# A change to a kernel

A Trainium2 kernel in raw Bass for eight cores. Each change is traced through the code before it is run; then its result is given, and at the end why.

## The reference

~~~python
import jax, jax.numpy as jnp
from jax import lax
import numpy as np
D_MODEL = 1024
BATCH = 2
SEQ = 8192
DEPTH = 2
D_MIX = D_MODEL
D_GMLP = D_MIX // 2
D_CONV = D_MIX - D_GMLP
GMLP_HEADS = 4
GMLP_HEAD_DIM = D_GMLP // GMLP_HEADS
CHUNK = 128
CONV_WIDTH = 31
CONV_GROUPS = 4
D_IN = 2 * D_GMLP + 2 * D_CONV
N_EXPERTS = 16
N_EXPERT_GROUPS = 4
EXPERTS_PER_GROUP = N_EXPERTS // N_EXPERT_GROUPS
TOP_K = 2
D_EXPERT = D_MODEL // 2
DEEPNORM_ALPHA = (2.0 * DEPTH) ** 0.25
DEEPNORM_BETA = (8.0 * DEPTH) ** -0.25
LN_EPS = 1e-5
kernel_name = "hybrid_gmlp_conformer_grouped_moe_deepnorm"
def _normalize(x):
    xf = x.astype(jnp.float32)
    mu = jnp.mean(xf, axis=-1, keepdims=True)
    var = jnp.mean(jnp.square(xf - mu), axis=-1, keepdims=True)
    return (xf - mu) * lax.rsqrt(var + LN_EPS)
def layer_norm(x, g, b):
    y = _normalize(x) * g.astype(jnp.float32) + b.astype(jnp.float32)
    return y.astype(x.dtype)
def gmlp_spatial_gating(u, v, v_ln_g, v_ln_b, w_s, b_s):
    B, S, _ = v.shape
    n_chunks = S // CHUNK
    vh = _normalize(v.reshape(B, S, GMLP_HEADS, GMLP_HEAD_DIM))
    vh = vh * v_ln_g.reshape(GMLP_HEADS, GMLP_HEAD_DIM).astype(jnp.float32) \
        + v_ln_b.reshape(GMLP_HEADS, GMLP_HEAD_DIM).astype(jnp.float32)
    vh = vh.astype(v.dtype).reshape(B, n_chunks, CHUNK, GMLP_HEADS, GMLP_HEAD_DIM)
    causal = jnp.tril(jnp.ones((CHUNK, CHUNK), dtype=bool))
    w = jnp.where(causal[None], w_s, jnp.zeros_like(w_s)).astype(v.dtype)
    mixed = jnp.einsum('hij,bnjhd->bnihd', w, vh) \
        + b_s.T.astype(v.dtype)[None, None, :, :, None]
    return u * mixed.reshape(B, S, D_GMLP)
def conformer_conv(a, g, conv_w, conv_b, gn_g, gn_b):
    h = a * jax.nn.sigmoid(g)
    B, S, C = h.shape
    h = lax.conv_general_dilated(
        h, conv_w[:, None, :].astype(h.dtype), window_strides=(1,),
        padding=[(CONV_WIDTH - 1, 0)], dimension_numbers=('NWC', 'WIO', 'NWC'),
        feature_group_count=C) + conv_b.astype(h.dtype)
    hn = _normalize(h.reshape(B, S, CONV_GROUPS, C // CONV_GROUPS)).reshape(B, S, C)
    hn = (hn * gn_g.astype(jnp.float32) + gn_b.astype(jnp.float32)).astype(h.dtype)
    return jax.nn.silu(hn)
def hybrid_mixer(x, w_in, b_in, v_ln_g, v_ln_b, w_s, b_s, conv_w, conv_b, gn_g, gn_b,
                 w_out, b_out):
    z = jnp.einsum('bsd,df->bsf', x, w_in) + b_in
    u, v, a, g = jnp.split(z, [D_GMLP, 2 * D_GMLP, 2 * D_GMLP + D_CONV], axis=-1)
    y_a = gmlp_spatial_gating(jax.nn.gelu(u), jax.nn.gelu(v), v_ln_g, v_ln_b, w_s, b_s)
    y_b = conformer_conv(a, g, conv_w, conv_b, gn_g, gn_b)
    y = jnp.concatenate([y_a, y_b], axis=-1)
    return jnp.einsum('bsf,fd->bsd', y, w_out) + b_out
def grouped_moe(x, w_router, router_bias, w_gate, w_up, w_down):
    B, S, D = x.shape
    t = x.reshape(B * S, D)
    T = t.shape[0]
    logits = t.astype(jnp.float32) @ w_router.astype(jnp.float32)
    scores = jax.nn.softmax(logits, axis=-1)
    sel = (scores + router_bias.astype(jnp.float32)).reshape(T, N_EXPERT_GROUPS, EXPERTS_PER_GROUP)
    group_score = lax.top_k(sel, TOP_K)[0].sum(-1)
    group = jnp.argmax(group_score, axis=-1)
    in_group = jnp.take_along_axis(sel, group[:, None, None], axis=1)[:, 0]
    _, local = lax.top_k(in_group, TOP_K)
    expert = group[:, None] * EXPERTS_PER_GROUP + local
    gate = jnp.take_along_axis(scores, expert, axis=-1)
    gate = gate / jnp.sum(gate, axis=-1, keepdims=True)
    combine = jnp.einsum('tk,tke->te', gate,
                         jax.nn.one_hot(expert, N_EXPERTS, dtype=jnp.float32)).astype(x.dtype)
    h = jax.nn.silu(jnp.einsum('td,edf->tef', t, w_gate)) * jnp.einsum('td,edf->tef', t, w_up)
    h = h * combine[:, :, None]
    out = jnp.einsum('tef,efd->td', h, w_down)
    return out.reshape(B, S, D)
def setup_inputs(seed: int = 0) -> dict:
    key = jax.random.key(seed)
    ks = jax.random.split(key, 24)
    f32 = jnp.float32
    def nrm(k, shape, scale):
        return jax.random.normal(k, shape, f32) * scale
    return {
        "x": jax.random.normal(ks[0], (BATCH, SEQ, D_MODEL), f32),
        "w_in": nrm(ks[1], (DEPTH, D_MODEL, D_IN), D_MODEL ** -0.5),
        "b_in": nrm(ks[2], (DEPTH, D_IN), 0.02),
        "v_ln_g": 1.0 + nrm(ks[3], (DEPTH, D_GMLP), 0.05),
        "v_ln_b": nrm(ks[4], (DEPTH, D_GMLP), 0.02),
        "w_spatial": nrm(ks[5], (DEPTH, GMLP_HEADS, CHUNK, CHUNK), CHUNK ** -0.5),
        "b_spatial": 1.0 + nrm(ks[6], (DEPTH, GMLP_HEADS, CHUNK), 0.1),
        "conv_w": nrm(ks[7], (DEPTH, CONV_WIDTH, D_CONV), CONV_WIDTH ** -0.5),
        "conv_b": nrm(ks[8], (DEPTH, D_CONV), 0.02),
        "gn_g": 1.0 + nrm(ks[9], (DEPTH, D_CONV), 0.05),
        "gn_b": nrm(ks[10], (DEPTH, D_CONV), 0.02),
        "w_out": nrm(ks[11], (DEPTH, D_MIX, D_MODEL), DEEPNORM_BETA * D_MIX ** -0.5),
        "b_out": nrm(ks[12], (DEPTH, D_MODEL), 0.02),
        "ln1_g": 1.0 + nrm(ks[13], (DEPTH, D_MODEL), 0.05),
        "ln1_b": nrm(ks[14], (DEPTH, D_MODEL), 0.02),
        "w_router": nrm(ks[15], (D_MODEL, N_EXPERTS), D_MODEL ** -0.5),
        "router_bias": nrm(ks[16], (N_EXPERTS,), 0.01),
        "w_gate": nrm(ks[17], (DEPTH, N_EXPERTS, D_MODEL, D_EXPERT), D_MODEL ** -0.5),
        "w_up": nrm(ks[18], (DEPTH, N_EXPERTS, D_MODEL, D_EXPERT), D_MODEL ** -0.5),
        "w_down": nrm(ks[19], (DEPTH, N_EXPERTS, D_EXPERT, D_MODEL), DEEPNORM_BETA * D_EXPERT ** -0.5),
        "ln2_g": 1.0 + nrm(ks[20], (DEPTH, D_MODEL), 0.05),
        "ln2_b": nrm(ks[21], (DEPTH, D_MODEL), 0.02),
    }
def reference(x, w_in, b_in, v_ln_g, v_ln_b, w_spatial, b_spatial, conv_w, conv_b, gn_g, gn_b,
              w_out, b_out, ln1_g, ln1_b, w_router, router_bias, w_gate, w_up, w_down,
              ln2_g, ln2_b):
    for l in range(DEPTH):
        mix = hybrid_mixer(x, w_in[l], b_in[l], v_ln_g[l], v_ln_b[l], w_spatial[l], b_spatial[l],
                           conv_w[l], conv_b[l], gn_g[l], gn_b[l], w_out[l], b_out[l])
        x = layer_norm(DEEPNORM_ALPHA * x + mix, ln1_g[l], ln1_b[l])
        ffn = grouped_moe(x, w_router, router_bias, w_gate[l], w_up[l], w_down[l])
        x = layer_norm(DEEPNORM_ALPHA * x + ffn, ln2_g[l], ln2_b[l])
    return x
~~~

## The kernel

This version passes the check below. Parts that the changes do not touch are left out, as marked.

~~~python
import numpy as np
import concourse.bass as bass
import concourse.mybir as mybir
from concourse.bass_utils import run_bass_kernel_spmd
from contextlib import ExitStack
F32 = mybir.dt.float32
BF16 = mybir.dt.bfloat16
AF = mybir.ActivationFunctionType
ALU = mybir.AluOpType
AX = mybir.AxisListType
D = 1024
DEPTH = 2
NT = 17
TOK = NT * 128
NE = 16
ALPHA = (2.0 * DEPTH) ** 0.25
EPS = 1e-5
CW = 31
CAP = 384
NSLOT = NE * CAP
BIG = 65536.0
NCORES = 8
I32 = mybir.dt.int32
DT_SIZE = {F32: 4, BF16: 2, I32: 4}
CELL = 256
class Op:
    __slots__ = ("eng", "fn", "deps", "dma", "idx", "sig", "sigval", "sem", "semval", "noinst", "t1", "group")
class Sched:
# ... lines 29 to 37 left out
        self.last = None
# ... lines 39 to 41 left out
    def _cells(self, ap):
# ... lines 43 to 45 left out
        row = 1
# ... lines 47 to 81 left out
    def add(self, eng, fn, reads=(), writes=(), dma=False, extra_deps=(), dur=0.1, nbytes=0, group=None):
        op = Op()
        op.eng, op.fn, op.dma, op.sig = eng, fn, dma, False
        op.noinst = False
        op.group = group
# ... lines 87 to 119 left out
        op.idx = len(self.ops[eng])
# ... lines 121 to 148 left out
        self.last = op
# ... lines 150 to 157 left out
    def tails(self):
        out = []
        for eng in self.ENGS:
# ... lines 161 to 163 left out
            last = {}
            for o in self.ops[eng]:
                if o.dma:
                    last[o.sem] = o
# ... lines 168 to 175 left out
                sems[("dma", q, i)] = es.enter_context(nc.semaphore("%sd_%s%d" % (self.prefix, q, i)))
# ... lines 177 to 194 left out
                e.wait_ge(self.sems[("dma",) + d.sem], d.semval)
# ... lines 196 to 205 left out
                            key, val = ("dma",) + d.sem, d.semval
# ... lines 207 to 212 left out
                        key = ("dma",) + op.sem
# ... lines 214 to 224 left out
                        ins.then_inc(sems[("dma",) + op.sem], 16)
# ... lines 226 to 228 left out
class Arena:
    def __init__(self, ap_f32, words):
        self.base = ap_f32
        self.words = words
        self.off = 0
    def reset(self, off=0):
        self.off = off
    def alloc(self, shape, dtype):
        n = 1
        for s in shape[1:]:
            n *= s
        nbytes = n * DT_SIZE[dtype]
        nbytes = (nbytes + CELL - 1) // CELL * CELL
        w = nbytes // 4
        assert self.off + w <= self.words, ("arena overflow", self.off, w, self.words)
        v = self.base[0:shape[0], self.off:self.off + w]
        self.off += w
        if dtype != F32:
            v = v.bitcast(dtype)
        v = v[:, 0:n]
        if len(shape) == 2:
            return v
        names = "abcdefg"[: len(shape) - 1]
        pat = "p (" + " ".join(names) + ") -> p " + " ".join(names)
        kw = {names[i]: shape[i + 1] for i in range(len(names) - 1)}
        return v.rearrange(pat, **kw)
class Run:
# ... lines 256 to 258 left out
        self.now = 0.0
    def spawn(self, gen, t=None):
        self.ths.append([self.now if t is None else t, gen, None])
    def go(self):
        while self.ths:
# ... lines 264 to 281 left out
            if y is None:
                if self.S.last is not None:
                    best[0] = max(best[0], self.S.last.t1)
# ... lines 285 to 288 left out
class Ring:
    def __init__(self, items):
        self.items = [[0.0, x] for x in items]
    def poll(self):
        return min(t for (t, _) in self.items) if self.items else None
    def get(self):
        yield self.poll
        while not self.items:
            yield self.poll
        it = min(self.items, key=lambda q: q[0])
        self.items.remove(it)
        return it[1]
# ... lines 301 to 307 stand in the diff
ORDER = tuple((q % 4) * 4 + q // 4 for q in range(16))
NJ = CAP // 128
NSEG = NSLOT // 128
def build_program():
    nc = bass.Bass("TRN2", target_bir_lowering=False, dynamic_dma_scratch_size=8192)
    xd = nc.dram_tensor("xd", [NSLOT, D], BF16).ap()
    gd = [nc.dram_tensor("gd%d" % l, [NSLOT, 2], F32).ap() for l in range(DEPTH)]
    wst = [[nc.dram_tensor("wst%d_%d" % (l, u), [128, 4096], BF16).ap() for u in range(3 * len(STAGED))] for l in range(DEPTH)]
    x1d = nc.dram_tensor("x1d", [TOK, D], F32).ap()
# ... lines 317 to 320 left out
    x_d = din("x", (TOK, D))
    hm_d = din("hm", (128, 1))
    w_in_d = din("w_in", (DEPTH, 4, 128, 4096))
    b_in_d = din("b_in", (DEPTH, 2048))
    vg_d = din("v_ln_g", (DEPTH, 512))
    vb_d = din("v_ln_b", (DEPTH, 512))
    wsp_d = din("w_spatial", (DEPTH, 4, 128, 128))
    bsp_d = din("b_spatial", (DEPTH, 4, 128))
    cw_d = din("conv_w", (DEPTH, CW, 512))
    cb_d = din("conv_b", (DEPTH, 512))
    gg_d = din("gn_g", (DEPTH, 512))
    gb_d = din("gn_b", (DEPTH, 512))
    w_out_d = din("w_out", (DEPTH, 2, 128, 4096))
    b_out_d = din("b_out", (DEPTH, D))
    l1g_d = din("ln1_g", (DEPTH, D))
    l1b_d = din("ln1_b", (DEPTH, D))
    wr_d = din("w_router", (D, NE))
    rb_d = din("router_bias", (NE,))
    wg_d = din("w_gate", (DEPTH, NE, 128, 4096))
    wu_d = din("w_up", (DEPTH, NE, 128, 4096))
    wd_d = din("w_down", (DEPTH, NE, 128, 4096))
    l2g_d = din("ln2_g", (DEPTH, D))
    l2b_d = din("ln2_b", (DEPTH, D))
# ... lines 344 to 350 stand in the diff
        def sb(name, shape, dt):
            return es.enter_context(nc.sbuf_tensor(name, list(shape), dt))
        ident = sb("ident", (128, 128), F32)
        identb = sb("identb", (128, 128), BF16)
        cmat = sb("cmat", (128, 128), F32)
        odiv = sb("odiv", (128, 128), BF16)
        utri = sb("utri", (128, 128), BF16)
        onesb = sb("onesb", (128, 128), BF16)
        ones_row = sb("ones_row", (1, 128), F32)
        epst = sb("epst", (128, 1), F32)
        mhalf = sb("mhalf", (128, 8), F32)
        ec1 = sb("ec1", (128, NE), F32)
        pri = sb("pri", (128, 4), F32)
        pm01 = sb("pm01", (128, 1), F32)
        pmbig = sb("pmbig", (128, 1), F32)
        wr = sb("wr", (128, 8, NE), F32)
        rb_bc = sb("rb_bc", (128, NE), F32)
        hm = sb("hm_sb", (128, 1), F32)
# ... lines 369 to 378 stand in the diff
        vq = Ring([(sb("vst%d" % q, (128, 4, 6), F32), sb("vmv%d" % q, (128, 4, 2), F32), sb("vr%d" % q, (128, 4), F32))
                   for q in range(2)])
        gseg = sb("gseg", (NSEG, 128, 2), F32)
        gcol = sb("gcol", (128, NSEG), F32)
        tcol = sb("tcol", (128, NSEG), I32)
        pidx = sb("pidx", (128, 1), F32)
        lnp = sb("lnp", (128, 4 * D), F32)
        stA = sb("stA", (128, 128), F32)
# ... lines 387 to 398 stand in the diff
        units = [A.alloc((128, 4096), BF16) for _ in range(NU)]
        moe0 = A.off
        def unit3(u, k):
            return units[u].rearrange("p (k f) -> p k f", k=k)
        wi = [unit3(2, 8), unit3(3, 8), unit3(1, 8), unit3(0, 8)]
        wo = [unit3(9, 8), unit3(10, 8)]
        A.reset(4 * UNIT // 4)
        xTb = [A.alloc((128, 8, NB), BF16) for _ in range(2)]
        dk_flat = A.alloc((128, 4 * 4096), BF16)
        Dk = [dk_flat[:, cc * CW * 128:(cc + 1) * CW * 128].rearrange("p (k c) -> p k c", c=128) for cc in range(4)]
        A.reset(11 * UNIT // 4)
        guT = [A.alloc((128, 4, NB), BF16) for _ in range(1)]
        hbufs = [A.alloc((128, 4, 30 + NB), BF16) for _ in range(2)]
        yT = [A.alloc((128, 8, NB), BF16) for _ in range(2)]
        sgR = Ring([A.alloc((128, NB), F32) for _ in range(2)])
        gvR = Ring([A.alloc((128, 512), F32) for _ in range(2)])
        nbR = Ring([A.alloc((128, 512), BF16) for _ in range(3)])
        sqR = Ring([A.alloc((128, 2, NB), BF16) for _ in range(2)])
        sdR = Ring([A.alloc((128, 2, NB), F32) for _ in range(2)])
        tbR = Ring([A.alloc((128, 2, NB), F32) for _ in range(1)])
# ... lines 419 to 425 stand in the diff
        xgR = Ring([A.alloc((128, 8, CAP), BF16) for _ in range(2)])
        hTR = Ring([A.alloc((128, 4, CAP), BF16) for _ in range(2)])
        sbR = Ring([A.alloc((128, CAP), F32) for _ in range(2)])
        yoR = Ring([A.alloc((128, D), F32) for _ in range(4)])
        xiR = Ring([A.alloc((128, D), BF16) for _ in range(6)])
# ... lines 431 to 438 left out
        def mm(out, lhsT, rhs, start, stop, tp=None):
            d = max(0.06, ncols(rhs) * 0.00047 * (4 if rhs.dtype == F32 else 1))
            if tp is None:
                return S.add("pe", lambda e: e.matmul(out, lhsT, rhs, start=start, stop=stop),
                             reads=[lhsT, rhs], writes=[out], dur=d)
            return S.add("pe", lambda e: e.matmul(out, lhsT, rhs, start=start, stop=stop, tile_position=tp),
                         reads=[lhsT, rhs], writes=[out], dur=d)
# ... lines 446 to 450 left out
        def act(out, in_, func, bias=None, scale=None):
            kw = {}
            if bias is not None:
                kw["bias"] = bias
            if scale is not None:
                kw["scale"] = scale
            d = 0.24 + ncols(out) / 1200.0
            st = SETS.get(func)
            if st is not None and st != tset[0]:
                tset[0] = st
                d += 1.3
            return S.add("act", lambda e: e.activation(out=out, in_=in_, func=func, **kw),
                         reads=[in_, bias, scale], writes=[out], dur=d)
# ... lines 464 to 468 left out
        def tsc(eng, out, in0, s1, s2, op0, op1=None):
            d = vdur(eng, out, False)
            if op1 is None:
                return S.add(eng, lambda e: e.tensor_scalar(out=out, in0=in0, scalar1=s1, scalar2=None, op0=op0),
                             reads=[in0, s1], writes=[out], dur=d)
            return S.add(eng, lambda e: e.tensor_scalar(out=out, in0=in0, scalar1=s1, scalar2=s2, op0=op0, op1=op1),
                         reads=[in0, s1, s2], writes=[out], dur=d)
# ... lines 476 to 478 left out
        def tt(eng, out, in0, in1, op):
            return S.add(eng, lambda e: e.tensor_tensor(out=out, in0=in0, in1=in1, op=op),
                         reads=[in0, in1], writes=[out], dur=vdur(eng, out, True))
        def cp(eng, out, in_):
            if eng == "act":
                return act(out, in_, AF.Copy)
            return S.add(eng, lambda e: e.tensor_copy(out=out, in_=in_), reads=[in_], writes=[out],
                         dur=vdur(eng, out, False))
# ... lines 487 to 494 left out
        def dma(q, out, in_, after=(), nbytes=0, group=None):
            return S.add(q, lambda e: e.dma_start(out=out, in_=in_), reads=[in_], writes=[out], dma=True,
                         extra_deps=after, dur=0.6 if q == "pool" else 0.3, nbytes=nbytes, group=group)
        def memset(eng, ap, val):
            return S.add(eng, lambda e: e.memset(ap, val), writes=[ap], dur=0.2)
# ... lines 500 to 514 left out
        cp("dve", identb[:, :], ident[:, :])
        tsc("dve", cmat[:, :], ident[:, :], 1.0 / 128.0, None, ALU.subtract)
        memset("dve", odiv[:, :], 1.0 / 128.0)
        memset("dve", ones_row[:, :], 1.0)
        memset("dve", epst[:, :], EPS)
        memset("dve", mhalf[:, :], -0.5)
# ... lines 521 to 527 stand in the diff
        asel(pm01[:, :], [[0, 1]], -96, 1)
        tsc("dve", pmbig[:, :], pm01[:, :], -BIG, BIG, ALU.mult, ALU.add)
        for j in range(NE):
            memset("dve", ec1[:, j:j + 1], j * CAP + 1.0 + BIG)
        for j in range(4):
# ... lines 533 to 539 stand in the diff
            e.reg_mov(bound[0], NSLOT - 1)
            bound[1] = e.alloc_register("token_bound")
            e.reg_mov(bound[1], TOK - 1)
        S.add("pool", set_bound)
        S.ops["pool"][-1].noinst = True
        F = {}
        def T1():
            return S.last.t1 if S.last is not None else RUN.now
        def W(key):
            return lambda: F.get(key)
        def done(key):
            F[key] = T1()
# ... lines 552 to 559 stand in the diff
            bcb = sA.alloc((128, 512), F32)
            bs_row = sA.alloc((1, 4, 128), F32)
            pc = P["pcol"]
            q = "act" if l == 0 else "sp"
            for (r0, src) in ((0, b_in_d), (16, cb_d), (20, gg_d), (24, gb_d), (28, vg_d)):
                n = 16 if r0 == 0 else 4
                dma(q, stA[r0:r0 + n, :], src[l].rearrange("(r p) -> r p", p=128), nbytes=8192, group=("stA", l))
            dma(q, stB[0:124, :], cw_d[l].rearrange("k (c p) -> (k c) p", p=128), nbytes=65536)
# ... lines 568 to 573 stand in the diff
            tr(ps[:, bk, 0:32], stA[0:32, :], ident[0:32, 0:32])
            tr(ps[:, bk, 128:252], stB[0:124, :], ident[0:124, 0:124])
            yield
            cp("dve", pc[:, 0:32], ps[:, bk, 0:32])
            cp("dve", P["cwc"][:, :], ps[:, bk, 128:252])
            yield
            mm(ps[:, bk, 0:4], cmat[:, :], pc[:, 16:20], True, True)
            yield
            cp("dve", pc[:, 32:36], ps[:, bk, 0:4])
            tsc("dve", pc[:, 36:40], pc[:, 12:16], 0.5, None, ALU.mult)
            tsc("dve", pc[:, 40:48], pc[:, 20:28], 0.5, None, ALU.mult)
            done(("cwc", l))
# ... lines 586 to 594 left out
            cp("dve", P["WmT"][:, :, :], pb)
            cp("dve", WmT32[:, :, :], pb)
            yield
            for h in range(4):
                mm(pb[:, h, :], bcb[:, h * 128:(h + 1) * 128], WmT32[:, h, :], True, False)
                mm(pb[:, h, :], ones_row[0:1, :], bs_row[0:1, h, :], False, True)
            yield
# ... lines 602 to 634 stand in the diff
        def l1_load(l):
            dma("sp", l1g_bc, l1g_d[l].partition_broadcast(128), nbytes=524288)
            dma("sp", l1b_bc, l1b_d[l].partition_broadcast(128), nbytes=524288)
        def uready(l, u):
            return W(("uf", l, u))
        def load_unit(u, src, after=()):
            return dma("pool", units[u].rearrange("p (a b) -> p a b", a=2), src.rearrange("p (a b) -> p a b", a=2),
                       after=after, nbytes=2 << 20)
        def weights_thread(l):
            if l == 0:
                yield (lambda: 0.0 if "early" in F else None)
            for (u, src) in ((0, w_in_d[l, 3]), (1, w_in_d[l, 2]), (2, w_in_d[l, 0]), (3, w_in_d[l, 1]),
                             (9, w_out_d[l, 0]), (10, w_out_d[l, 1])):
                if l > 0:
                    yield W(("un", l - 1, u))
                load_unit(u, src, F["early"] if l == 0 else ())
# ... lines 651 to 661 stand in the diff
            if l > 0:
                for u in (5, 6, 7, 8):
                    yield W(("un", l - 1, u))
            cw3 = prm[l]["cwc"][:, :].rearrange("p (k c) -> p k c", c=4)
            for cc in range(4):
                for (k0, k1) in ((0, 16), (16, CW)):
                    nk = k1 - k0
                    tt("dve", Dk[cc][:, k0:k1, :], cmat[:, :].unsqueeze(1).to_broadcast([128, nk, 128]),
                       cw3[:, k0:k1, cc].unsqueeze(2).to_broadcast([128, nk, 128]), ALU.mult)
                    yield
                done(("dk", l, cc))
        def iscatter_add(dst, idx, in_, after):
            return S.add("pool", lambda e: e.indirect_dma_start(
                out=dst, out_offset=bass.IndirectOffsetOnAxis(ap=idx, axis=0), in_=in_, in_offset=None,
                bounds_check=bound[1], oob_is_err=False, compute_op=ALU.add), reads=[idx, in_], writes=[], dma=True,
                extra_deps=after, dur=1.6, nbytes=3 << 18)
        def iscatter(dst, idx, in_, after, nbytes):
            return S.add("pool", lambda e: e.indirect_dma_start(
# ... lines 680 to 686 stand in the diff
                bn_stats(st[:, 6 * c:6 * c + 6], xt[:, c * 512:(c + 1) * 512])
            yield
            bn_aggr(mv[:, :], st[:, :])
            yield
            tsc("dve", mv[:, 1:2], mv[:, 1:2], eps, None, ALU.add)
            yield
            poolpow(r[:, 0:1], mv[:, 1:2], 1)
# ... lines 694 to 699 stand in the diff
            tt("pool" if S.free["pool"] + 1.4 < S.free["dve"] else "dve", xt, xt, g_bc, ALU.mult)
            yield
            tt("dve", xt, xt, b_bc, ALU.add)
            yield
        def bc3(a2, k):
# ... lines 705 to 711 stand in the diff
                nx[0] += 1
                v = rsc[:, q * 64:q * 64 + 64]
                if dt != F32:
                    v = v.bitcast(dt)
                return v[:, 0:n]
            def t3(a):
                return a.rearrange("p (t e) -> p t e", t=T)
# ... lines 719 to 726 stand in the diff
            eb = tmp(E, BF16)
            ab = tmp(2 * T)
            red(mx, lgv, ALU.max)
            tt("dve", t3(ex), lgv, bc3(mx, NE), ALU.subtract)
            yield
# ... lines 732 to 735 left out
            tt("dve", t3(sc), t3(ex), bc3(sm, NE), ALU.mult)
            tt("dve", t3(sel), t3(sc), bc1(rb_bc[:, :], T), ALU.add)
            yield
            def first_max(m, srcv, eq):
                red(m, g3(srcv), ALU.max)
                tt("dve", g3(k1), g3(srcv), bc3(m, 4), ALU.is_equal)
                tt("dve", g3(k1), g3(k1), bc1(pri[:, :], G), ALU.mult)
                red(gk, g3(k1), ALU.max)
                tt("dve", g3(eq), g3(k1), bc3(gk, 4), ALU.is_equal)
            first_max(m1, sel, e1)
            yield
            stt(sel, e1, -1.0e30, sel, ALU.mult, ALU.add)
            first_max(m2, sel, e2)
            yield
            tt("dve", m1, m1, m2, ALU.add)
            red(sm, g3(m1), ALU.max)
            tt("dve", g3(m2), g3(m1), bc3(sm, 4), ALU.is_equal)
            tt("dve", g3(m2), g3(m2), bc1(pri[:, :], T), ALU.mult)
            red(mx, g3(m2), ALU.max)
            tt("dve", g3(m1), g3(m2), bc3(mx, 4), ALU.is_equal)
            yield
            tt("dve", e1, e1, e2, ALU.add)
            tt("dve", g3(e1), g3(e1), bc3(m1, 4), ALU.mult)
            if bi == 0:
# ... lines 760 to 765 stand in the diff
            ebv = t3(eb)
            mm(ps_pos[:, 0:E], utri[:, :], eb, True, T == 1)
            for t in range(T - 1):
                mm(pos[:, t + 1:T, :], onesb[:, :], ebv[:, t:t + 1, :].to_broadcast([128, T - 1 - t, NE]), False, t == T - 2)
            for t in range(T):
                mm(ps_tot[:, 0:NE], onesb[:, :], ebv[:, t, :], t == 0, t == T - 1)
            tt("dve", ex, e1, sc, ALU.mult)
            red(sm, t3(ex), ALU.add)
            tsc("dve", sm, sm, ALPHA, None, ALU.mult)
            if bi == 0:
                tsc("dve", sm, sm, 1.0e-30, None, ALU.max)
            recip(sm, sm)
            tt("dve", t3(ex), t3(ex), bc3(sm, NE), ALU.mult)
# ... lines 779 to 781 left out
            tt("dve", t3(rk), pos, bc1(cnt, T), ALU.add)
            tt("dve", cnt, cnt, ps_tot[:, 0:NE], ALU.add)
            banks.put(bk, T1())
# ... lines 785 to 808 left out
        scatters = [[] for _ in range(DEPTH)]
        gscat = [[] for _ in range(DEPTH)]
# ... lines 811 to 814 left out
        fills = []
        def mixer(l):
            P = prm[l]
            pcol, WmT, Ch, brow = P["pcol"], P["WmT"], P["Ch"], P["brow"]
            full = [bi for bi in range(nblk) if not (l > 0 and bi == 0)]
            X = {}
            def cols(bi):
                return (96, 32) if bi not in full else (0, 128 * blocks[bi][1])
            def in_tile(bi, j, i):
                xt = yield from xR.get()
# ... lines 825 to 827 left out
                else:
                    after = [d for g in range(4) for d in y_adds[l - 1][g][-NJ:]]
# ... lines 830 to 847 left out
            def x_thread():
                for bi in range(nblk):
                    i0, T = blocks[bi]
# ... lines 851 to 899 left out
            def gn_pair(bi, pr, bk, n):
# ... lines 901 to 906 left out
                b2 = yield from banks.get()
# ... lines 908 to 1022 left out
            def v_thread():
                for bi in range(nblk):
# ... lines 1025 to 1027 left out
                    i0, T = blocks[bi]
# ... lines 1029 to 1044 left out
                    for f2 in range(2):
                        bk = yield from banks.get()
                        for q in range(2):
                            fc = 2 * f2 + q
                            for k in range(8):
                                mm(ps[:, bk, q * 256:q * 256 + n], wi[0][:, k, fc * 128:(fc + 1) * 128],
                                   xTb[bi % 2][:, k, 0:n], k == 0, k == 7)
                        RUN.spawn(u_evict(bi, f2, bk, n), T1())
                        yield
                    done(("vdone", l, bi))
                    yield W(("u", l, bi, 0))
                    yield W(("u", l, bi, 1))
                    RUN.spawn(mix_blk(bi, T))
                    yield 0.0
                F[("uf", l, 2)] = F[("uf", l, 3)] = F[("uf", l, 4)] = F[("vdone", l, nblk - 1)]
            def o_tile(bi, j, bk):
                i = blocks[bi][0] + j
                xt = X[i]
                xt2 = xt.rearrange("p (a b) -> p a b", a=2)
# ... lines 1064 to 1075 stand in the diff
                    b2 = yield from banks.get()
                    pb = ps[:, b2, :].rearrange("p (a b) -> p a b", a=4)
                    for q in range(4):
                        tr(pb[:, q, :], xt[:, (4 * h + q) * 128:(4 * h + q + 1) * 128], ident[:, :])
                    yield
# ... lines 1081 to 1093 stand in the diff
                for bi in full:
                    T = blocks[bi][1]
                    y = yT[bi % 2]
                    for pr in range(2):
                        yield W(("gn", l, bi, pr))
                        yield W(("mix", l, bi, pr))
                    if bi - 3 in full:
                        yield W(("routed", l, bi - 3))
                    for j in range(T):
                        bk = yield from opair.get()
                        for hf in range(2):
                            for k in range(8):
                                mm(ps[:, bk + hf, :], y[:, k, j * 128:(j + 1) * 128], wo[hf][:, k, :], k == 0, False)
                            mm(ps[:, bk + hf, :], onesb[0:65, :], brow[:, 512 + hf * 512:1024 + hf * 512], False, True)
                            if hf == 0:
                                yield
                        RUN.spawn(o_tile(bi, j, bk), T1())
# ... lines 1111 to 1142 stand in the diff
            for th in (x_thread, p_thread, a_thread, v_thread, b_thread, r_thread):
                RUN.spawn(th())
        staged = [{} for _ in range(DEPTH)]
        def usrc(l, u):
            e_, m = divmod(u, 3)
            return (wg_d, wu_d, wd_d)[m][l, ORDER[e_]]
# ... lines 1149 to 1155 stand in the diff
                    continue
# ... lines 1157 to 1163 stand in the diff
            def first_rows(u):
                return xd_reads[l][:6] if NPRE <= u < NU else []
            def load_thread():
                for u in range(3 * NE):
                    if u < NU:
                        yield uready(l, u) if u < NPRE else (lambda: RUN.now if len(xd_reads[l]) >= 6 else None)
                    else:
                        yield (lambda u=u: G.get(("read", u - NU)))
                    if u // 3 in STAGED:
                        yield (lambda u=u: RUN.now if u in staged[l] else None)
                        src, op = staged[l][u]
                        dma("sp" if u < 11 else "pool", units[u % NU], src, after=[op] + first_rows(u), nbytes=1 << 20)
                    else:
                        load_unit(u % NU, usrc(l, u), first_rows(u))
                    G[("u", u)] = T1()
                    yield 0.0
            def s0_thread():
                yield mixed
                for e_ in range(NE):
# ... lines 1183 to 1285 left out
            def free_thread():
                last = {q % NU: q for q in range(3 * NE)}
# ... lines 1288 to 1301 left out
        def fallback(l):
# ... lines 1303 to 1324 left out
            for i in range(t0, NT):
                xt = ft[i % 2]
# ... lines 1327 to 1339 left out
            for e_ in range(NE):
                for (w_, src) in zip(fw, (wg_d, wu_d, wd_d)):
                    rdma("pool", w_.rearrange("p (a b) -> p a b", a=2), src[l, e_].rearrange("p (a b) -> p a b", a=2))
                for (c0, n) in fblocks:
                    for fc in range(4):
# ... lines 1345 to 1351 left out
                        radd("dve", lambda e, o=h_, a_=sg_, b_=pu: e.tensor_tensor(out=o, in0=a_, in1=b_, op=ALU.mult),
                             [sg_, pu], [h_])
                    for j in range(n // 128):
                        i = (c0 + j * 128) // 128
                        xt = ft[i % 2]
                        rdma("sp", xt, x1d[i * 128:(i + 1) * 128, :], after=[stored[i]] if i in stored else [])
                        for hf in range(2):
                            for fc in range(4):
                                rmm(ps[:, 4 + hf, :], fh[:, fc, j * 128:(j + 1) * 128],
# ... lines 1361 to 1367 stand in the diff
                        stored[i] = rdma("sp", x1d[i * 128:(i + 1) * 128, :], xt)
            ends = R.tails()
            for d in ends:
                if not d.dma:
# ... lines 1372 to 1384 left out
            fb_regions.append(R)
        out_dmas = []
        def final(l):
            A.reset()
            tiles = [A.alloc((128, D), F32) for _ in range(16)]
            def tile(bi, j, i):
                xt = tiles[i - 1]
                yield W(("un", l, (i - 1) // 2))
                yield W(("stored", l))
                dma("sp" if j == 0 else "act", xt, x1d[i * 128:(i + 1) * 128, :],
                    after=[d for g in range(4) for d in y_adds[l][g][-NJ:]], nbytes=1 << 19)
                yield
                yield from ln_tile(xt, l2g_bc, l2b_bc, EPS / ALPHA ** 2)
                out_dmas.append(dma("sp", out_d[(i - 1) * 128:i * 128, :], xt, nbytes=1 << 19))
            for bi in range(1, nblk):
                i0, T = blocks[bi]
                for j in range(T):
                    RUN.spawn(tile(bi, j, i0 + j))
# ... lines 1403 to 1416 stand in the diff
        RUN.spawn(weights_thread(0))
        RUN.spawn(dk_thread(0))
        for l in range(DEPTH):
            mixer(l)
            ft = moe(l)
            def next_thread():
                yield W(("go", l))
                RUN.spawn(ft())
# ... lines 1425 to 1432 stand in the diff
                    l2_load(l)
            RUN.spawn(next_thread())
            RUN.spawn(stage_thread(l))
            RUN.go()
# ... lines 1437 to 1480 left out
~~~

## The check

Each version is built for the chip and then run in the instruction-level simulator with its race detector on. The run must end, and the outputs must be finite and agree with the reference within bounds. A version can fail by a data race, a semaphore race, a deadlock, NaN or inf, wrong values, a read of memory that it has not written, or a refusal by the build. The simulator fills memory that was never written with NaN and refuses most reads of bytes that still belong to an earlier tile.

## Change 1, to the kernel above

~~~diff
--- before.py
+++ after.py
@@ -301,7 +301,7 @@
     def put(self, x, t):
         self.items.append([t, x])
 NB = 256
-NU = 15
+NU = 16
 NPRE = 11
 STAGED = (0, 1, 2, 3, 6, 8, 10, 12)
 UNIT = 8192
@@ -344,7 +344,7 @@
     out_d = nc.dram_tensor("out", [2048, D], F32, kind="ExternalOutput").ap()
     S = Sched()
     RUN = Run(S)
-    AW = 174592 // 4
+    AW = 181248 // 4
     blocks = [(0, 1)] + [(1 + 2 * b, 2) for b in range(8)]
     nblk = len(blocks)
     with ExitStack() as es:
@@ -369,10 +369,10 @@
         cnt_a = [sb("cnt%d" % q, (128, NE), F32) for q in range(DEPTH)]
         flag_a = [sb("flag%d" % q, (128, 1), I32) for q in range(DEPTH)]
         flagf = sb("flagf", (128, 1), F32)
-        idxs_a = [[sb("idxs%d_%d" % (q, b), (128, 2, 2), I32) for b in range(nblk)] for q in range(DEPTH)]
-        gab_a = [[sb("gab%d_%d" % (q, b), (128, 2, 2, 2), F32) for b in range(nblk)] for q in range(DEPTH)]
-        cov_b = [sb("cov%d" % b, (128, 2, NE), F32) for b in range(nblk)]
-        lg_b = [sb("lg%d" % b, (128, 2, NE), F32) for b in range(3)]
+        idxs_a = [sb("idxs%d" % q, (128, 2 * nblk, 2), I32) for q in range(DEPTH)]
+        gab_a = [sb("gab%d" % q, (128, 2 * nblk, 2, 2), F32) for q in range(DEPTH)]
+        cov_t = sb("cov", (128, 2 * nblk, NE), F32)
+        lg_t = sb("lg", (128, 6, NE), F32)
         rsc = sb("rsc", (128, 16 * 64), F32)
         lnq = Ring([(sb("lnst%d" % q, (128, 12), F32), sb("lnmv%d" % q, (128, 2), F32), sb("lnr%d" % q, (128, 2), F32))
                     for q in range(4)])
@@ -387,12 +387,9 @@
         stB = sb("stB", (128, 128), F32)
         l1g_bc, l1b_bc = lnp[:, 0:D], lnp[:, D:2 * D]
         l2g_bc, l2b_bc = lnp[:, 2 * D:3 * D], lnp[:, 3 * D:4 * D]
-        prm = []
-        for l in range(DEPTH):
-            prm.append(dict(
-                pcol=sb("pcol%d" % l, (128, 64), F32), cwc=sb("cwc%d" % l, (128, 124), F32),
-                WmT=sb("WmT%d" % l, (128, 4, 128), BF16), Ch=sb("Ch%d" % l, (128, 4, 128), F32),
-                brow=sb("brow%d" % l, (65, 1536), BF16)))
+        prm = [dict(pcol=sb("pcol", (128, 64), F32), cwc=sb("cwc", (128, 124), F32),
+                    WmT=sb("WmT", (128, 4, 128), BF16), Ch=sb("Ch", (128, 4, 128), F32),
+                    brow=sb("brow", (65, 1536), BF16))] * DEPTH
         arena_t = sb("arena", (128, AW), F32)
         ps = es.enter_context(nc.psum_tensor("ps", [128, 8, 512], F32))
         A = Arena(arena_t[:, :], AW)
@@ -419,7 +416,6 @@
         stR = Ring([A.alloc((128, NB), F32) for _ in range(2)])
         x32R = Ring([A.alloc((128, 8, 128), F32) for _ in range(1)])
         xbR = Ring([A.alloc((128, D), BF16) for _ in range(6)])
-        zrow = xbR.items[4][1]
         xciR = Ring([A.alloc((128, D), BF16) for _ in range(2)])
         xR = Ring([A.alloc((128, D), F32) for _ in range(7)])
         A.reset(moe0)
@@ -521,7 +517,6 @@
         memset("dve", onesb[:, :], 1.0)
         memset("dve", gseg[:, :, 0:1], 0.0)
         memset("dve", gseg[:, :, 1:2], 65536.0)
-        memset("pool", zrow[:, :], 0.0)
         memset("pool", utri[:, :], 1.0)
         asel(utri[:, :], [[1, 128]], -1, -1)
         memset("pool", pm01[:, :], 1.0)
@@ -533,7 +528,7 @@
             memset("dve", pri[:, j:j + 1], 4.0 - j)
         for q in range(2):
             memset("dve", cnt_a[q][:, :], 0.0)
-            memset("dve", prm[q]["brow"][:, :], 0.0)
+        memset("dve", prm[0]["brow"][:, :], 0.0)
         bound = [None, None]
         def set_bound(e):
             bound[0] = e.alloc_register("slot_bound")
@@ -552,8 +547,11 @@
         def params_thread(l):
             P = prm[l]
             if l > 0:
-                yield 60.0
-                yield W(("params", l - 1))
+                yield W(("go", l - 1))
+            sR = Arena(lnp[:, 0:2 * D], 2 * D)
+            rowf = sR.alloc((65, 1536), F32)
+            rt = sR.alloc((65, 768), BF16)
+            memset("dve", rowf[:, :], 0.0)
             sA = Arena(lnp[:, 2 * D:4 * D], 2 * D)
             wsp = sA.alloc((128, 4, 128), F32)
             WmT32 = sA.alloc((128, 4, 128), F32)
@@ -568,6 +566,9 @@
             dma(q, wsp[:, :, :], wsp_d[l].rearrange("h i j -> i h j"), nbytes=262144)
             dma(q, bcb[:, :], vb_d[l].partition_broadcast(128), nbytes=262144)
             dma(q, bs_row[:, :, :], bsp_d[l].rearrange("(o h) j -> o h j", o=1), nbytes=2048)
+            for r in (0, 32, 64):
+                dma(q, rowf[r:r + 1, 0:512], b_in_d[l, 512:1024].rearrange("(o n) -> o n", o=1), nbytes=2048, group=("row", l))
+                dma(q, rowf[r:r + 1, 512:1536], b_out_d[l].rearrange("(o n) -> o n", o=1), nbytes=4096, group=("row", l))
             if l == 0:
                 F["early"] = [o for o in S.ops["act"] if o.dma] + [o for o in S.ops["sp"] if o.dma]
             bk = yield from banks.get()
@@ -602,33 +603,18 @@
             cp("dve", P["Ch"][:, :, :], pb)
             banks.put(bk, T1())
             yield
-            sA.reset()
-            rowf = sA.alloc((65, 768), F32)
-            rt = sA.alloc((65, 768), BF16)
-            memset("dve", rowf[:, :], 0.0)
             for half in range(2):
                 for r in (0, 32, 64):
-                    if half == 0:
-                        dma(q, rowf[r:r + 1, 0:512], b_in_d[l, 512:1024].rearrange("(o n) -> o n", o=1), nbytes=2048,
-                            group=("row", l, half))
-                        dma(q, rowf[r:r + 1, 512:768], b_out_d[l, 0:256].rearrange("(o n) -> o n", o=1), nbytes=1024,
-                            group=("row", l, half))
-                    else:
-                        dma(q, rowf[r:r + 1, :], b_out_d[l, 256:1024].rearrange("(o n) -> o n", o=1), nbytes=3072,
-                            group=("row", l, half))
-                yield
-                for r in (0, 32, 64):
-                    cp("dve", rt[:, :], rowf[:, :])
+                    rf = rowf[:, half * 768:half * 768 + 768]
+                    cp("dve", rt[:, :], rf)
                     cp("dve", P["brow"][r:r + 1, half * 768:(half + 1) * 768], rt[r:r + 1, :])
                     if r < 64:
-                        tt("dve", rowf[:, :], rowf[:, :], rt[:, :], ALU.subtract)
+                        tt("dve", rf, rf, rt[:, :], ALU.subtract)
                     yield
             done(("params", l))
-            if l == 0:
-                l1_load(0)
-            else:
-                yield 250.0
-                l2_load(0)
+            l1_load(l)
+            if l > 0:
+                l2_load(l - 1)
         def l2_load(l):
             dma("sp", l2g_bc, l2g_d[l].partition_broadcast(128), nbytes=524288)
             dma("sp", l2b_bc, l2b_d[l].partition_broadcast(128), nbytes=524288)
@@ -651,11 +637,16 @@
                 F[("w", l, u)] = T1()
                 yield 0.0
         def fill_thread():
-            yield 100.0
-            for a0 in range(0, NSEG, NSEG // 8):
-                fills.append(dma("pool", xd.rearrange("(a p) c -> p a c", p=128)[:, a0:a0 + NSEG // 8, :],
-                                 zrow[:, :].unsqueeze(1).to_broadcast([128, NSEG // 8, D]), nbytes=3 << 19))
-                yield RUN.now + 4.0
+            yield 60.0
+            for q in range(DEPTH):
+                fills.append(dma("act", gd[q].rearrange("(a p) o -> a p o", p=128), gseg[:, :, :], nbytes=49152))
+            mm(ps[:, 7, 0:1], utri[:, :], onesb[:, 0:1], True, True)
+            cp("dve", pidx[:, :], ps[:, 7, 0:1])
+            for bi, (i0, T) in enumerate(blocks):
+                for j in range(T):
+                    tsc("pool", gab_a[0][:, 2 * bi + j, :, 1], pidx[:, 0:1].to_broadcast([128, 2]), (i0 + j) * 128.0, None, ALU.add)
+                yield RUN.now + 3.0
+            cp("pool", gab_a[1][:, 2:, :, 1], gab_a[0][:, 2:, :, 1])
             F["fills"] = RUN.now
         def dk_thread(l):
             yield W(("cwc", l))
@@ -680,7 +671,7 @@
                 out=dst, out_offset=bass.IndirectOffsetOnAxis(ap=idx, axis=0), in_=in_, in_offset=None,
                 bounds_check=bound[0], oob_is_err=False), reads=[idx, in_], writes=[], dma=True, extra_deps=after,
                 dur=1.1, nbytes=nbytes)
-        def ln_tile(xt, g_bc, b_bc, eps):
+        def ln_tile(xt, g_bc, b_bc, eps, split=False):
             q = yield from lnq.get()
             st, mv, r = q
             for c in range(2):
@@ -694,6 +685,15 @@
             yield
             tsc("dve", r[:, 1:2], mv[:, 0:1], r[:, 0:1], -1.0, ALU.mult, ALU.mult)
             yield
+            if split:
+                for c in range(2):
+                    act(xt[:, c * 512:c * 512 + 512], xt[:, c * 512:c * 512 + 512], AF.Identity, bias=r[:, 1:2], scale=r[:, 0:1])
+                lnq.put(q, T1())
+                for c in range(2):
+                    v = slice(c * 512, c * 512 + 512)
+                    tt("dve", xt[:, v], xt[:, v], g_bc[:, v], ALU.mult)
+                    tt("dve", xt[:, v], xt[:, v], b_bc[:, v], ALU.add)
+                return
             act(xt, xt, AF.Identity, bias=r[:, 1:2], scale=r[:, 0:1])
             lnq.put(q, T1())
             yield
@@ -705,7 +705,7 @@
             return a2.unsqueeze(2).to_broadcast([128, a2.shape[1], k])
         def bc1(a2, t):
             return a2.unsqueeze(1).to_broadcast([128, t, a2.shape[1]])
-        def route_block(l, bi, T):
+        def route_block(l, bi, T, last):
             nx = [0]
             def tmp(n, dt=F32):
                 q = nx[0]
@@ -719,8 +719,9 @@
             def g3(a):
                 return a.rearrange("p (g e) -> p g e", e=4)
             E, G = T * NE, T * 4
-            lgv = lg_b[bi % 3][:, 0:T, :]
-            idxs, gab, cov = idxs_a[l][bi], gab_a[l][bi], cov_b[bi]
+            g0 = 2 * (bi % 3)
+            lgv = lg_t[:, g0:g0 + T, :]
+            idxs, gab, cov = (q[:, 2 * bi:2 * bi + T] for q in (idxs_a[l], gab_a[l], cov_t))
             mx, sm = tmp(T), tmp(T)
             ex, sc, sel, k1, e1, e2 = tmp(E), tmp(E), tmp(E), tmp(E), tmp(E), tmp(E)
             m1, m2, gk = tmp(G), tmp(G), tmp(G)
@@ -760,6 +761,8 @@
                 tsc("dve", e1, e1, pm01[:, 0:1], None, ALU.mult)
             cp("dve", eb, e1)
             yield
+            if not last:
+                yield T1() + 5.0
             bk = yield from banks.get()
             ps_pos, ps_tot = ps[:, bk, 0:64], ps[:, bk, 64:96]
             pos = t3(ps_pos[:, 0:E])
@@ -1064,12 +1067,13 @@
                 stt(xt2, xt2, ALPHA, ps[:, bk:bk + 2, :], ALU.mult, ALU.add)
                 opair.put(bk, T1())
                 yield
-                yield from ln_tile(xt, l1g_bc, l1b_bc, EPS)
+                yield from ln_tile(xt, l1g_bc, l1b_bc, EPS, bi == nblk - 1)
                 x1_stores[l][i] = dma("sp", x1d[i * 128:(i + 1) * 128, :], xt,
                                       after=[x1_reads[l - 1][i]] if l else [], nbytes=1 << 19)
                 yield 0.0
                 xb = yield from xbR.get()
-                cp("act", xb, xt)
+                if bi < nblk - 1:
+                    cp("act", xb, xt)
                 F[("xb", l, i)] = xb
                 x32 = yield from x32R.get()
                 for h in range(2):
@@ -1081,13 +1085,15 @@
                     any_cp(x32[:, 4 * h:4 * h + 4, :], pb)
                     banks.put(b2, T1())
                     yield
+                if bi == nblk - 1:
+                    cp("act", xb, xt)
                 xR.put(xt, x1_stores[l][i].t1)
                 b2 = yield from banks.get()
                 for k in range(8):
                     mm(ps[:, b2, 0:NE], x32[:, k, :], wr[:, k, :], k == 0, k == 7)
                 x32R.put(x32, T1())
                 yield
-                cp("dve", lg_b[bi % 3][:, j, :], ps[:, b2, 0:NE])
+                cp("dve", lg_t[:, 2 * (bi % 3) + j, :], ps[:, b2, 0:NE])
                 banks.put(b2, T1())
                 done(("lg", l, bi, j))
             def b_thread():
@@ -1111,32 +1117,36 @@
                         yield
                     done(("bo", l, bi))
                 F[("uf", l, 9)] = F[("uf", l, 10)] = F[("bo", l, nblk - 1)]
-            def scatter_rows(bi, i0, T):
-                yield W(("idx", l, bi))
+            def scatter_rows(bi, b0, i0, T):
+                yield W(("idx", l, b0))
                 after = fills + (xd_reads[l - 1] if l else [])
                 for j in range(T):
                     xb = F[("xb", l, i0 + j)]
                     for h in range(2):
-                        scatters[l].append(iscatter(xd, idxs_a[l][bi][:, j, h:h + 1], xb, after, 1 << 18))
+                        scatters[l].append(iscatter(xd, idxs_a[l][:, 2 * bi + j, h:h + 1], xb, after, 1 << 18))
                     xbR.put(xb, T1())
                 done(("rows", l, bi))
             def r_thread():
                 if l == 0:
                     yield W("fills")
-                for bi in full:
-                    i0, T = blocks[bi]
-                    for j in range(T):
-                        yield W(("lg", l, bi, j))
-                    RUN.spawn(scatter_rows(bi, i0, T))
-                    yield from route_block(l, bi, T)
-                    done(("routed", l, bi))
-                    after = fills
-                    yield W(("rows", l, bi))
-                    for j in range(T):
-                        for h in range(2):
-                            gscat[l].append(iscatter(gd[l], idxs_a[l][bi][:, j, h:h + 1], gab_a[l][bi][:, j, h, :],
-                                                     after, 1 << 13))
-                    yield
+                for bi in full[:-1]:
+                    last = bi == nblk - 2
+                    bs = (bi, bi + 1) if last else (bi,)
+                    for b2 in bs:
+                        for j in range(blocks[b2][1]):
+                            yield W(("lg", l, b2, j))
+                    for b2 in bs:
+                        RUN.spawn(scatter_rows(b2, bi, *blocks[b2]))
+                    yield from route_block(l, bi, sum(blocks[b2][1] for b2 in bs), last)
+                    for b2 in bs:
+                        done(("routed", l, b2))
+                    for b2 in bs:
+                        yield W(("rows", l, b2))
+                        for j in range(blocks[b2][1]):
+                            for h in range(2):
+                                gscat[l].append(iscatter(gd[l], idxs_a[l][:, 2 * b2 + j, h:h + 1],
+                                                         gab_a[l][:, 2 * b2 + j, h, :], fills, 1 << 13))
+                        yield
                 red(flagf[:, :], cnt_a[l][:, :], ALU.max)
                 tsc("dve", flag_a[l][:, :], flagf[:, :], float(CAP), None, ALU.is_gt)
                 done(("routing", l))
@@ -1149,7 +1159,7 @@
         def stage_thread(l):
             if l == 0:
                 yield W("fills")
-            yield RUN.now + 30.0
+            yield RUN.now + (20.0 if l == 0 else 60.0)
             n = 0
             for u in range(3 * NE):
                 if u // 3 not in STAGED:
@@ -1157,7 +1167,7 @@
                 staged[l][u] = (wst[l][n], dma("pool", wst[l][n].rearrange("p (a b) -> p a b", a=2),
                                                usrc(l, u).rearrange("p (a b) -> p a b", a=2), nbytes=3 << 20))
                 n += 1
-                yield RUN.now + 18.0
+                yield RUN.now + 13.0
         def moe(l):
             G = {}
             mixed = W(("go", l))
@@ -1361,7 +1371,7 @@
                                     wd_v[:, fc, hf * 512:(hf + 1) * 512], fc == 0, fc == 3)
                         xt2 = xt.rearrange("p (a b) -> p a b", a=2)
                         bi, t = (0, 0) if i == 0 else ((i - 1) // 2 + 1, (i - 1) % 2)
-                        cv = cov_b[bi][:, t, e_:e_ + 1]
+                        cv = cov_t[:, 2 * bi + t, e_:e_ + 1]
                         radd("dve", lambda e, o=xt2, a_=ps[:, 4:6, :], s_=cv: e.scalar_tensor_tensor(
                             out=o, in0=a_, scalar=s_, in1=o, op0=ALU.mult, op1=ALU.add),
                             [ps[:, 4:6, :], cv, xt2], [xt2])
@@ -1403,14 +1413,6 @@
         dma("sp", hm[:, :], hm_d)
         dma("sp", wr[:, :, :], wr_d.rearrange("(k p) e -> p k e", p=128), nbytes=65536)
         dma("sp", rb_bc[:, :], rb_d.partition_broadcast(128), nbytes=8192)
-        for q in range(DEPTH):
-            fills.append(dma("act", gd[q].rearrange("(a p) o -> a p o", p=128), gseg[:, :, :], nbytes=49152))
-        mm(ps[:, 7, 0:1], utri[:, :], onesb[:, 0:1], True, True)
-        cp("dve", pidx[:, :], ps[:, 7, 0:1])
-        for bi, (i0, T) in enumerate(blocks):
-            for q in range(DEPTH):
-                for j in range(T):
-                    tsc("pool", gab_a[q][bi][:, j, :, 1], pidx[:, 0:1].to_broadcast([128, 2]), (i0 + j) * 128.0, None, ALU.add)
         RUN.spawn(params_thread(0))
         RUN.spawn(params_thread(1))
         RUN.spawn(fill_thread())
@@ -1425,8 +1427,6 @@
                 if l + 1 < DEPTH:
                     RUN.spawn(weights_thread(l + 1))
                     RUN.spawn(dk_thread(l + 1))
-                    yield RUN.now + 150.0
-                    l1_load(l + 1)
                 else:
                     final(l)
                     yield RUN.now + 150.0
~~~

### Trace

1. Hunks in order.
- `NU` 15→16 and `AW` 174592→181248 B: one more 8192 B unit, arena +6656 B.
- `idxs_a`, `gab_a`, `cov` merged into single tensors indexed `2*bi+j`, and `lg` into one indexed `2*(bi%3)+j`.
- `prm`: one parameter set aliased for both layers.
- `zrow`, its memset and the zero fill of `xd` removed; `brow` memset once.
- `params_thread`: layer 1 waits `("go", 0)`; `rowf`/`rt` placed in `lnp[:, 0:2*D]`; row DMAs moved up; `l1_load(l)`, `l2_load(l-1)` at the end.
- `fill_thread`: now the `gd` fills, `pidx` through PSUM bank 7, token column of `gab_a`.
- `ln_tile(split)`; `route_block(last)` with T up to 4.
- `o_tile`: `cp("act", xb, xt)` moved for the last block.
- `scatter_rows`/`r_thread`: blocks 7 and 8 routed together.
- Delays in `stage_thread`; `cov_t` in `fallback`; preamble and the `l1_load(l+1)` call removed.

2. Space. Added: 6656 B. Removed, one parameter set per partition: `pcol` 256 + `cwc` 496 + `WmT` 1024 + `Ch` 2048 + `brow` 3072 = 6896 B. The merged tensors hold 18 rows, the same as 9×2: `idxs` 144, `gab` 288, `cov` 1152, `lg` 384 B, unchanged. The total falls by about 240 B.
Arena, expert phase: `moe0` = 16×8192 = 131072. Printed rings: `xgR` 12288, `hTR` 6144, `sbR` 3072, `yoR` 16384, `xiR` 12288 = 50176. Sum 181248, equal to `AW`, and the assert is `<=`. Before the change: 122880+50176 = 173056 ≤ 174592, a slack of 1536 B. Lines 431–438 are left out; the printed allocations fit exactly.
Mixer phase: from 11×8192 = 90112, plus `guT` 2048, `hbufs` 2×2304, `yT` 8192, `sgR` 2048, `gvR` 4096, `nbR` 3072, `sqR` 2048, `sdR` 4096, `tbR` 2048, `stR` 2048, `x32R` 4096, `xbR` 12288, `xciR` 4096, `xR` 28672 = 173568, inside the limit.

3. `sR` arena: 2048 words. `rowf` (65,1536) F32 = 1536 words; `rt` 768×2 = 1536 B = 384 words; 1920 ≤ 2048. Is `rowf` read unwritten? `memset("dve", rowf[:, :], 0.0)` covers all 65 partitions, then rows 0, 32, 64 take columns 0:512 and 512:1536. Half 0 is 0:768 and half 1 is 768:1536, the old column layout: `b_in` 512, then `b_out` 0:256, then 256:1024. `rf` and `rt` both start at partition 0; the `brow` copies start at 0/32/64 as before. `l1_load(l)` overwrites these bytes after the last subtract is recorded, and `dma` declares `writes=[out]`.

4. Shared `prm`. Does layer 1 overwrite parameters that mixer 0 still needs? `yield W(("go", l - 1))` holds the thread; `moe` names that key `mixed`, and `s0_thread` waits on it before taking rows. The line that sets `"go"` is left out. The `memset` on `rowf` also destroys `l1g_bc`, whose last reader is `ln_tile` in `o_tile` of block 8, ahead of that block's logits and routing. `RUN.go()` loops `while self.ths`, so `params_thread(1)` ends within the first run: `l1_load(1)` and `l2_load(0)` are recorded before `mixer(1)` is spawned. `brow` rows other than 0/32/64 stay zero from the single memset, since nothing writes them. `dk_thread(1)` waits `("cwc", 1)`.

5. `fill_thread`. `mm(ps[:, 7, 0:1], ...)` now lands mid-mixer without `banks.get()`. Could its `start=True` clear the written-bits of an open group in bank 7? The Trainium skill's page "PSUM — Partial Sum Buffer" states that a first matmul clears the bits of the whole bank on the quadrants written. The printed groups (k = 0..7 in `v_thread`, `b_thread`, `o_tile`) contain no `yield` between start and stop, and that page gives matmuls program order, so a group is not split. A second question: is column 0 overwritten between a group's end and its evacuation? That happens only if bank 7 is held at simulated time 60; the ring membership of bank 7 is left out. `mm` and `cp` are recorded with no yield between, both with declared operands, so `pidx` is right either way.

6. `gab_a` token column. bi=0, T=1 writes row 0; bi=1 writes rows 2, 3 with (1+j)·128; bi=8 writes rows 16, 17 with 15·128, 16·128. Row 1 is never written. `cp("pool", gab_a[1][:, 2:, :, 1], gab_a[0][:, 2:, :, 1])` reads rows 2..17, all written, all in SBUF, legal for GpSimd. Layer 1 has `full` = 1..8 and uses rows 2..17 only. `r_thread` for layer 0 waits `"fills"`, set after the copy.

7. Joint routing. `full[:-1]` ends at bi = 7 = `nblk-2`; T = 2+2 = 4. `g0` = 2·(7%3) = 2, so `lgv` is rows 2:6; block 7 writes rows 2, 3 and block 8 (8%3 = 2) rows 4, 5. `idxs/gab/cov` take rows 14:18. E = 64 fits each 64-word `tmp` slot and `ps_pos` 0:64; G = 16; `ab` 8. Position matmuls, t = 0, 1, 2: broadcasts of 3, 2, 1 into `pos[:, t+1:4]`, accumulating on columns written by the `utri` matmul; `ps_tot` starts only after them. Deadlock? Block 8 in `b_thread` waits `("routed", l, 5)`, which is set earlier. `xbR` has 6 buffers; blocks 6, 7, 8 hold at most 6, and block 6 releases after its own routing. `xb` is written before `done(("lg", ...))` in both branches. The split layer norm applies the same three operations per 512-column half.

8. Removed fill of `xd`. Old writer: the broadcast DMA of `zrow` over all `NSLOT` = 6144 rows. Remaining writer: `iscatter(xd, ...)`. Layer 0 scatters two rows per token: 2·(2048+32) = 4160 rows, the first 96 rows of block 0 being masked by `pm01`. At least 6144−4160 = 1984 rows stay unwritten. Are they read? The load lines are left out, but the printed shapes fix the extent: `xiR` tiles (128, D), `xgR` (128, 8, `CAP`), `NJ` = 3, and no hunk alters the expert phase. An expert receives on average 260 of its 384 slots, so the 128-row loads cover unwritten rows of `xd`.

9. What the read yields. The simulator fills never-written memory with NaN; its refusal is stated for bytes belonging to an earlier tile, and `xd` is a DRAM tensor with no earlier owner. NaN rows enter `xi`, are transposed into columns of `xg`, and pass through gate, up, activation and down matmuls. Each slot is its own column, then its own `yo` row; the gate 0.0 from `gseg` gives NaN·0 = NaN. Those rows carry token 65536 > `TOK-1`, and `iscatter_add` has `oob_is_err=False`, so they never reach `x1d`. A matmul-style transpose with the identity could also mix the NaN across rows of a tile. NaN in SBUF and PSUM on the way is certain in layer 0.

10. Weighing. Space, the build and the recorded orders close on printed lines. The bank-7 matmul is a possible fault, dependent on left-out lines, giving wrong values at the end. The read of unwritten `xd` rows happens on every schedule, in the first expert of layer 0. It may be reported as an unwritten read, or tolerated because the rows are dropped; with NaN fill and no refusal for DRAM, the most likely first report is NaN on the way.

Verdict before the run: it produces NaN or inf (chance of passing: 36 in 100).

### Result

The version produced NaN or inf.

~~~text
NonfiniteError: xd has 63488 nan elements, 48.4375%
~~~

## Trying a fix

Steps 8 and 9 found this fault: the message's 63488 NaN elements of `xd` are 62 rows of 1024 in a 128-row read (48.4375%). A repair can restore finite contents before the scatters. Step 5's unreserved bank 7 also gets a ring bank.

~~~diff
--- before.py
+++ after.py
@@ -417,4 +417,5 @@
         x32R = Ring([A.alloc((128, 8, 128), F32) for _ in range(1)])
         xbR = Ring([A.alloc((128, D), BF16) for _ in range(6)])
+        zrow = xbR.items[4][1]
         xciR = Ring([A.alloc((128, D), BF16) for _ in range(2)])
         xR = Ring([A.alloc((128, D), F32) for _ in range(7)])
@@ -518,4 +519,5 @@
         memset("dve", gseg[:, :, 0:1], 0.0)
         memset("dve", gseg[:, :, 1:2], 65536.0)
+        memset("pool", zrow[:, :], 0.0)
         memset("pool", utri[:, :], 1.0)
         asel(utri[:, :], [[1, 128]], -1, -1)
@@ -641,6 +643,8 @@
             for q in range(DEPTH):
                 fills.append(dma("act", gd[q].rearrange("(a p) o -> a p o", p=128), gseg[:, :, :], nbytes=49152))
-            mm(ps[:, 7, 0:1], utri[:, :], onesb[:, 0:1], True, True)
-            cp("dve", pidx[:, :], ps[:, 7, 0:1])
+            bk = yield from banks.get()
+            mm(ps[:, bk, 0:1], utri[:, :], onesb[:, 0:1], True, True)
+            cp("dve", pidx[:, :], ps[:, bk, 0:1])
+            banks.put(bk, T1())
             for bi, (i0, T) in enumerate(blocks):
                 for j in range(T):
@@ -648,4 +652,8 @@
                 yield RUN.now + 3.0
             cp("pool", gab_a[1][:, 2:, :, 1], gab_a[0][:, 2:, :, 1])
+            for a0 in range(0, NSEG, NSEG // 8):
+                fills.append(dma("pool", xd.rearrange("(a p) c -> p a c", p=128)[:, a0:a0 + NSEG // 8, :],
+                                 zrow[:, :].unsqueeze(1).to_broadcast([128, NSEG // 8, D]), nbytes=3 << 19))
+                yield RUN.now + 4.0
             F["fills"] = RUN.now
         def dk_thread(l):
~~~

Eight DMAs write all 6144 rows of `xd`, and `F["fills"]` is set only afterwards, so every scatter carries them in `after`. `zrow` aliases a ring buffer and adds no space; should `xb` data replace the zeros first, the filler stays finite and its rows are dropped. The ring bank cannot strike an open group. The remaining risk is a fault behind the NaN, in the joint routing, the shared parameters or left-out lines of the expert phase. Chance of passing: 77 in 100.

The patched version passed the check.

The pass confirms that filling `xd` before the scatters removes the NaN; the patched version was not run on a chip. The patch cures the fault. It gives back one part of the change, the removed fill, so layer 0's routing and staging wait for it again. The `banks.get()` hunk was not tested alone, and "cannot strike an open group" rests on left-out lines: the ring's contents and the holders' code.

## Why change 1 failed

The deciding rule comes from the check and the message: a non-finite value in an accessed region of `xd` stops the run, even if the rows are dropped later. Before the change, the zero fill in `fill_thread` protected the unchanged expert loads.

On a chip (not run) the empty rows would hold stale bytes; `bounds_check=bound[1]` likely drops their outputs, but the printed code does not settle whether a transpose spreads a stale NaN.

The trace in hindsight. Step 8 decided it; its numbers recount correctly, though the load extent was inferred from shapes, the lines being left out. Step 2, "The merged tensors hold 18 rows", is false for `lg`, which holds 6; its 384 B is right. Step 8's "no hunk alters the expert phase" is too broad: `NU` = 16 changes `units[u % NU]` in `load_thread`, though no hunk touches the row loads. Step 10's "first expert of layer 0" was a guess the message does not confirm. The message names `xd` itself, so step 9's path through SBUF and PSUM was likely never reached; the doubt between refusal, tolerance and NaN is settled. Steps 4 and 5 rested on left-out lines, so step 10's "close on printed lines" claims too much for the recorded orders. The patched version takes a ring bank for the matmul of step 5, so its pass does not tell whether the use of bank 7 was a fault.

To carry over. When a change removes the fill of a DRAM slot buffer that an indirect scatter writes only in part, count the scattered rows against the rows that the later fixed-size loads cover. Dropping the empty slots' results downstream does not make the load itself finite.
